# A change to a kernel

A Trainium2 kernel in Tile. Each change is traced through the code before it is run; then its result is given, and at the end why.

## The inputs

From the reference program:

~~~python
D_MODEL = 1024
BATCH = 1
SEQ = 256
DEPTH = 2
N_MIXERS = 3
N_HEADS = 8
HEAD_DIM = D_MODEL // N_HEADS
ROT_DIM = HEAD_DIM // 4
ROPE_THETA = 500000.0
MOBA_BLOCK = 256
MOBA_TOPK = 3
Q_CHUNK = 16
POOL_WINDOWS = (2, 4, 8, 16)
N_POOL_GROUPS = len(POOL_WINDOWS)
POOL_GROUP_DIM = D_MODEL // N_POOL_GROUPS
CONV_WIDTH = 3
D_FF = 4 * D_MODEL
NORM_EPS = 1e-6
NEG_INF = -1e30
CHUNK = 64
N_A_LAYERS = DEPTH // 2
N_B_LAYERS = DEPTH - N_A_LAYERS
MLA_HEADS = 8
Q_LORA = 384
KV_LORA = 256
NOPE_DIM = 128
ROPE_DIM = 64
V_DIM = 128
ROPE_THETA_2 = 10000.0
Q_BLOCK = 128
B_HEADS = 16
B_HEAD_DIM = 64
LEFT_CHUNKS = 8
BAND = (LEFT_CHUNKS + 1) * CHUNK
MAX_REL = 256
REL_TABLE = MAX_REL + CHUNK
D_FF_2 = -(-8 * D_MODEL // (3 * 256)) * 256
EPS = 1e-6
_drawn_inputs = setup_inputs
def setup_inputs(seed=0):
    out = dict(first_inputs(seed))
    for name, value in second_inputs(seed + 1).items():
        if name != "x":
            out[name + "_2"] = value
    return out
def setup_inputs(seed=0):
    import zlib
    import numpy as np
    out = dict(_drawn_inputs(seed))
    spreads = {}
    factors = {'norm_mix': 4.478, 'mla_g_q_2': 4.225, 'b_rel_table_2': 3.767}
    for name, (base, spread) in spreads.items():
        noise = np.random.default_rng([zlib.crc32(name.encode()), seed]).standard_normal(out[name].shape)
        drawn = base * np.exp(spread * noise) if base else spread * noise
        out[name] = __import__('jax').numpy.asarray(drawn.astype(out[name].dtype))
    for name, factor in factors.items():
        out[name] = (out[name] * factor).astype(out[name].dtype)
    return out
~~~

## The kernel

This version passes the check below. Parts that the changes do not touch are left out, as marked.

~~~python
# ... lines 1 to 5 stand in the diff
from concourse import mybir
F32 = mybir.dt.float32
R32 = mybir.dt.float32r
BF = mybir.dt.bfloat16
I32 = mybir.dt.int32
AF = mybir.ActivationFunctionType
OP = mybir.AluOpType
AX = mybir.AxisListType
P = 128
S = 256
D = 1024
KD = D // P
# ... lines 18 to 31 left out
ROWS = {"norm_mlp": (0, 16), "norm_final": (16, 8), "pool_scale": (24, 8), "attn_pre_g_2": (32, 16),
        "attn_post_g_2": (48, 16), "ffn_pre_g_2": (64, 16), "ffn_post_g_2": (80, 16),
        "kv_src_g_2": (96, 8), "mla_g_q_2": (104, 3), "mla_g_kv_2": (107, 2)}
NROWS = 109
# ... lines 36 to 41 stand in the diff
        self.splits = [s if callable(s[0]) else (lambda t, s=s: t[:, s[0], s[1]],) * 2 for s in splits]
        self.raw = self.hi = self.lo = None
class Stream:
    def __init__(self, nc, pool, chunks, n_raw, n_split):
# ... lines 46 to 51 stand in the diff
        c = self.chunks[self.di]
        c.raw = self.pool.tile([P, c.k, c.c], F32, name="raw", tag="raw", bufs=self.n_raw)
        for ks, cs, src in c.parts:
            self.nc.sync.dma_start(c.raw[:, ks, cs], src)
        self.di += 1
    def _split(self):
        c = self.chunks[self.sj]
        if self.ss == 0:
            c.hi = self.pool.tile([P, c.k, c.c], R32, name="hi", tag="hi", bufs=self.n_split)
            c.lo = self.pool.tile([P, c.k, c.c], R32, name="lo", tag="lo", bufs=self.n_split)
        dst, src = c.splits[self.ss]
        hi, lo, raw = dst(c.hi), dst(c.lo), src(c.raw)
        self.nc.scalar.activation(hi, raw, AF.Copy)
        self.nc.vector.tensor_sub(lo, raw, hi.bitcast(F32))
        self.ss += 1
        if self.ss == len(c.splits):
            c.raw = None
            self.ss = 0
# ... lines 70 to 83 stand in the diff
        return c
    def free(self, n=1):
        for c in self.chunks[self.freed:self.freed + n]:
            c.hi = c.lo = None
# ... lines 88 to 94 stand in the diff
        rp = ctx.enter_context(tc.tile_pool(name="rp", bufs=1))
        sp = ctx.enter_context(tc.tile_pool(name="sp", bufs=1))
        pp = ctx.enter_context(tc.tile_pool(name="pp", bufs=1, space=bass.MemoryType.PSUM))
        _body(nc, tc, A, out, cp, wp, rp, sp, pp, probe)
def _chunks(A):
    full = slice(None)
    cs = []
    def add(key, w, k0, k, c0, c, splits=None):
        src = w[k0 * P:(k0 + k) * P, c0:c0 + c].rearrange("(k p) c -> p k c", p=P)
        if splits is None:
            h = (k + 1) // 2
            splits = [(slice(0, h), full), (slice(h, k), full)]
        cs.append(Chunk(key, k, c, [(full, full, src)], splits))
    wqkv = A["attn_w_qkv"][0]
    wr = wqkv.rearrange("(k p) c -> p k c", p=P)
    q4 = [(slice(2 * i, 2 * i + 2), full) for i in range(4)]
    cs.append(Chunk(("wv", 0), 8, 256, [(k, c, wr[:, k, 2048:2304]) for k, c in q4], q4))
    for c in range(1, 4):
        add(("wv", c), wqkv, 0, 8, 2048 + 256 * c, 256)
    for hp in range(4):
        add(("wq", hp), wqkv, 0, 8, 256 * hp, 256)
        add(("wk", hp), wqkv, 0, 8, 1024 + 256 * hp, 256)
    def rows2(key, w, nk):
        for c in range(nk // 2):
            add((key, c), w, 2 * c, 2, 0, 1024)
    rows2("wo", A["attn_w_o"][0], KD)
    def mlp(i):
        for c in range(16):
            add(("up", i, c), A["mlp_w_up"][i], 0, 8, 256 * c, 256)
        for mp in range(4):
            for q in range(4):
                add(("down", i, mp, q), A["mlp_w_down"][i], 8 * q, 8, 256 * mp, 256)
    mlp(0)
    pool = A["pool_w"][0].rearrange("g (k p) c -> p (g k) c", p=P)
    cs.append(Chunk("pool", 8, 256, [(full, full, pool)], [(slice(2 * g, 2 * g + 2), full) for g in range(4)]))
    mlp(1)
    wa = A["mla_w_a_2"][0]
    add(("wa", 0), wa, 0, 8, 384, 256)
    add(("wa", 1), wa, 0, 8, 0, 256)
    war = wa.rearrange("(k p) c -> p k c", p=P)
    cs.append(Chunk(("wa", 2), 8, 256,
# ... lines 136 to 143 stand in the diff
             (lambda t: t[:, :, 256:384].rearrange("p k (h c) -> p k h c", h=2),
              lambda t: t.rearrange("p k (h c) -> p k h c", h=2)[:, :, :, 128:192])])
    rows2("mo", A["mla_w_o_2"][0], KD)
    def ffn_in(i):
        for c in range(11):
            add(("gate", i, c), A["ffn_w_gate_2"][i], 0, 8, 256 * c, 256)
            add(("fup", i, c), A["ffn_w_up_2"][i], 0, 8, 256 * c, 256)
    ffn_in(0)
    rows2("fdown", A["ffn_w_down_2"][0], KF2)
    wkv = A["w_kv_shared_2"]
    for c in range(4):
        add(("bv", c), wkv, 0, 8, 1024 + 256 * c, 256)
    for j in range(4):
        add(("bq", j), A["b_w_q_2"][0], 0, 8, 256 * j, 256)
        add(("bk", j), wkv, 0, 8, 256 * j, 256)
    rows2("bo", A["b_w_o_2"][0], KD)
    ffn_in(1)
    rows2("ldown", A["ffn_w_down_2"][1], KF2)
    return cs
def _body(nc, tc, A, out, cp, wp, rp, sp, pp, probe):
    mm = nc.tensor.matmul
    act = nc.scalar.activation
    tt = nc.vector.tensor_tensor
    stt = nc.vector.scalar_tensor_tensor
# ... lines 168 to 175 left out
    def acc():
        return pp.tile([P, 2, S], F32, name="acc", tag="acc", bufs=4)
# ... lines 178 to 181 left out
    def ch(t):
        return slice(t * P, (t + 1) * P)
    nc.scalar.preload_act_table(AF.Sin)
    ident = cp.tile([P, P], F32, name="ident")
    nc.scalar.dma_start(ident, A["consts"][:, 0:P])
    nmr = cp.tile([16, P], F32, name="nmr")
    nc.scalar.dma_start(nmr, A["norm_mix"].rearrange("l (k c) -> (l k) c", c=P))
    x_tok = R([P, 2, D], name="x_tok")
    for hf, q in ((0, nc.sync), (1, nc.scalar)):
        for t in range(2):
            hs = slice(512 * hf, 512 * hf + 512)
            q.dma_start(x_tok[:, t, hs], A["x"][0, ch(t), hs])
    st = Stream(nc, wp, _chunks(A), 4, 3)
    for _ in range(4):
        st.dma()
    cst = cp.tile([P, 2 * P + 4], F32, name="cst")
    nc.gpsimd.dma_start(cst, A["consts"][:, P:NC_COLS])
    tab = R([P, 6, S], name="tab1")
    cos2 = cp.tile([P, S], F32, name="cos2")
    sin2 = cp.tile([P, S], F32, name="sin2")
    rope_t = ((tab[:32, 0], tab[:32, 1]), (cos2, sin2))
    def load_pos(i):
# ... lines 204 to 215 stand in the diff
    nc.vector.memset(nhalf, -0.5)
    mone = cp.tile([P, 2], F32, name="mone")
    nc.vector.memset(mone, -1.0)
    xT = cp.tile([P, KD, S], F32, name="xT")
# ... lines 220 to 222 left out
    def flush():
        while evq and not hold[0]:
            evq.popleft()()
    def advance(point):
        for th in list(threads):
            if th[1] != point:
                continue
            if th[2] > 1:
                th[2] -= 1
                continue
            try:
                w = next(th[0])
# ... lines 235 to 237 left out
    def both():
        advance("pre")
        flush()
        advance("post")
        flush()
    def step(f, evac=None, pump=2):
        f()
        advance("pre")
        if pump:
            st.pump(1)
        if evac is not None:
            evq.append(evac)
        flush()
# ... lines 251 to 256 stand in the diff
        while threads:
            both()
    def mmA(ps, c, X, wk, xk, ms, first, last=False, cols=None):
        n = len(wk)
        for i in range(n):
            for p, (w, x) in enumerate(((c.hi, X[0]), (c.lo, X[0]), (c.hi, X[1]))):
                for j, m in enumerate(ms):
                    mm(ps[:, m], w[:, wk[i], cols[j] if cols else ch(m)], x[:, xk[i], :],
                       start=first and i == 0 and j == 0 and p == 0,
                       stop=last and i == n - 1 and p == 2, skip_group_check=True)
    def mmB(outs, c, X, wk, xk, first, last=False, cols=slice(None), ts=(0, 1), each=False):
        n = len(wk)
# ... lines 269 to 280 stand in the diff
            mm(ps[:, col + t:col + t + 1], s1[:, ch(t)], ones, start=True, stop=True, skip_group_check=True)
    def rsqrt(o, v):
        nc.gpsimd.tensor_tensor(o, v, nhalf[:, :v.shape[-1]], op=OP.pow)
    def small(n):
        return sp.tile([P, n], F32, name="small", tag="small", bufs=16)
    def r_cols(Ssum):
        ps = ptile()
        sum_cols(ps, 0, Ssum)
        v = small(2)
        nc.vector.tensor_scalar(v, ps[:, 0:2], 1.0 / D, EPS, op0=OP.mult, op1=OP.add)
        r = small(2)
        rsqrt(r, v)
        return r
    def bcast(cols, dst, eng="act"):
        n = cols.shape[-1]
# ... lines 296 to 307 left out
    def rchain(Ssum, res):
        Ssum.total()
        yield "post"
        r = r_cols(Ssum)
        yield "post"
        rb = rb_tile()
        bcast(r, rb)
        res["r"], res["rb"] = r, rb
        hold[0] = False
    class Sum:
# ... lines 318 to 320 left out
        def add(self, src, a, b, scale=None, last=False):
            kw = {} if scale is None else {"scale": scale}
            if self.t is None:
                self.t = sp.tile([P, 2, S], F32, name="ssum", tag="ssum", bufs=3)
            if not any(self.have[a:b]):
                act(self.t[:, a:b], src, AF.Square, **kw)
            else:
                assert all(self.have[a:b])
                q = w2()
                act(q[:, a:b], src, AF.Square, **kw)
                e = nc.vector if last else nc.gpsimd
                e.tensor_tensor(self.t[:, a:b], self.t[:, a:b], q[:, a:b], op=OP.add)
            for i in range(a, b):
                self.have[i] = True
        def total(self):
            if self.have[1]:
                tt(self.t[:, 0], self.t[:, 0], self.t[:, 1], OP.add)
                self.have[1] = False
# ... lines 339 to 341 left out
    def res_evac(c, ps, X, g, Ssum, a, b, scale=None):
        xs = xT[:, 2 * c + a:2 * c + b, :]
        tt(xs, ps[:, a:b], xs, OP.add)
        for m in range(2 * c + a, 2 * c + b):
            split_to(X[0][:, m], X[1][:, m], xT[:, m], g[:, m:m + 1])
        Ssum.add(xs, a, b)
    ps = ptile()
    nc.tensor.transpose(ps[:, :16], nmr, ident[:16, :16])
    gm = cp.tile([P, 16], F32, name="gm")
# ... lines 351 to 379 stand in the diff
        kk = w1()[:n]
# ... lines 381 to 387 stand in the diff
        nc.vector.tensor_scalar(kk, kk, MAGIC, None, op0=OP.subtract)
        yield "pre"
        for cc in (C1, C2, C3):
            stt(ang, kk, -cc, ang, op0=OP.mult, op1=OP.add)
        yield "pre"
        nc.vector.tensor_scalar(ang, ang, PI_SAFE, -PI_SAFE, op0=OP.min, op1=OP.max)
        stt(kk, ang, -1.0, ang, op0=OP.mult, op1=OP.max)
        nc.vector.tensor_scalar(kk, kk, -1.0, math.pi / 2, op0=OP.mult, op1=OP.add)
        yield "pre"
        act(sin, ang, AF.Sin)
        act(cos, kk, AF.Sin)
        yield "post"
        nc.vector.tensor_scalar(sin, sin, sgn, None, op0=OP.mult)
    tabs = {}
    identb = cp.tile([P, P], BF, name="identb")
    trib = cp.tile([P, P], BF, name="trib")
    blkb = cp.tile([P, P], BF, name="blkb")
# ... lines 405 to 415 stand in the diff
        ak, aq, bk, bq = tab[:, 2], tab[:, 3], tab[:32, 4], tab[:32, 5]
        nc.vector.tensor_copy(ak, rb[:, 0])
        tt(ak[:32], rb[:32, 0], cos, OP.mult)
        tt(bk, rb[:32, 0], sin, OP.mult)
# ... lines 420 to 422 left out
        yield "post"
        p2 = ptile()
        nc.tensor.transpose(p2[:, :NROWS], rows[:NROWS], ident[:NROWS, :NROWS])
        nc.vector.tensor_copy(cols[:, :NROWS], p2[:, :NROWS])
        f0, p0 = ROWS["norm_final"][0], ROWS["attn_pre_g_2"][0]
        tt(ga, cols[:, f0:f0 + KD], cols[:, p0:p0 + KD], OP.mult)
    def gcol(name, layer=0):
        r0 = ROWS[name][0] + KD * layer
        return cols[:, r0:r0 + KD]
    spawn(setup(), "pre", 2)
# ... lines 433 to 442 left out
    def neg_max(s):
        m = small(2)
        nc.vector.tensor_reduce(m[:, 0:1], s[:, 0:128], AX.X, OP.max, negate=True)
        nc.vector.tensor_reduce(m[:, 1:2], s[:, 128:384], AX.X, OP.max, negate=True)
        return m
    def p_transposed(p):
        pt = ptile()
        for i in range(3):
            nc.tensor.transpose(pt[:, ch(i)], p[:, ch(i)], ident)
        pT = scr("pT", [P, 384], bufs=2)
        act(pT, pt[:, :384], AF.Copy)
        return pT
    def pv(o, pT, v, cs):
        mm(o, v[:, 0, cs], pT[:, 0:256], start=True, stop=False, skip_group_check=True)
        mm(o[:, 128:256], v[:, 1, cs], pT[:, 256:384], start=False, stop=True, skip_group_check=True)
    def scores(s, pairs, mask):
        for q0, n, k in ((0, 128, 0), (128, 256, 128)):
            for i, (q, kk) in enumerate(pairs):
                mm(s[:, k:k + n], q[:, q0:q0 + 128], kk[:, :n], start=(i == 0),
# ... lines 462 to 468 stand in the diff
        yield "pre"
# ... lines 470 to 476 stand in the diff
        pv(o[:, :S], pT, v, cs)
        act(O[0][:, h], o[:, :S], AF.Copy)
        tt(O[1][:, h], o[:, :S], O[0][:, h].bitcast(F32), OP.subtract)
        done.add(h)
    def wait_for(ready, k):
        while k not in ready:
            assert threads
            both()
    def proj_features(key, O, ready, evac):
        bs = [acc() for _ in range(4)]
        for c in range(3):
            w = st.next((key, c))
            for kk in range(2):
                k = 2 * c + kk
                wait_for(ready, k)
                def f():
                    for i, b in enumerate(bs):
                        mmA(b, w, O, [kk], [k], [0, 1], k == 0, cols=[ch(2 * i), ch(2 * i + 1)])
# ... lines 495 to 497 left out
        for k in (6, 7):
            wait_for(ready, k)
# ... lines 500 to 504 left out
    def full(b):
        return b.rearrange("p a s -> p (a s)")
    def proj_tokens(key, get, nk, ready, after, tail=1):
        bs = [[full(acc()) for _ in range(2)] for _ in range(2)]
        def f(w, ks, outs, first, last):
            for i, k in enumerate(ks):
                X_, xk = get(k)
                for p_, (w_, x_) in enumerate(((w.hi, X_[0]), (w.lo, X_[0]), (w.hi, X_[1]))):
                    for t, n in outs:
                        mm(bs[t][n], x_[:, xk, ch(t)], w_[:, k % 2, 512 * n:512 * n + 512],
                           start=first and i == 0 and p_ == 0, stop=last and i == len(ks) - 1 and p_ == 2,
                           skip_group_check=True)
        nch = nk // 2
        al = [(t, n) for t in range(2) for n in range(2)]
        for c in range(nch - tail):
            w = st.next((key, c))
            for k in (2 * c, 2 * c + 1):
                if ready is not None:
                    wait_for(ready, k)
                step(lambda: f(w, [k], al, k == 0, False))
            st.free()
        if ready is not None:
# ... lines 527 to 532 stand in the diff
                     (lambda t=t: after(t, n, bs[t])) if c == nch - 1 else None, pump=0 if t else 2)
        st.free(tail)
        flush()
    v = R([P, 2, D], name="v")
    qT = R([P, KD, S], name="qT")
    kT = R([P, KD, S], name="kT")
    O = (R([P, KD, S], R32, "oh"), R([P, KD, S], R32, "ol"))
    def v_evac(b, c, rc):
# ... lines 541 to 547 stand in the diff
            step(lambda: mmB([b[:, 0], b[:, 1]], w, X, K4[hf], K4[hf], hf == 0, hf == 1),
                 (lambda b=b, c=c: v_evac(b, c, rc1)) if hf else None)
        st.free()
    def rope_evac(b, dst, hp, which):
        a, bb = tabs[which]
        d = dst[:, 2 * hp:2 * hp + 2]
        tt(d, b, a[:, None, :].to_broadcast([P, 2, S]), OP.mult)
        sh = w2()[:32]
        nc.vector.stream_shuffle(sh, b[:32], mask=[(q + 16) % 32 for q in range(32)])
        tt(sh, sh, bb[:, None, :].to_broadcast([32, 2, S]), OP.mult)
        tt(d[:32], d[:32], sh, OP.add)
    ready = set()
    for hp in range(4):
        for key, dst, which in (("wq", qT, "q"), ("wk", kT, "k")):
            w = st.next((key, hp))
            b = acc()
            for hf in range(2):
                step(lambda: mmA(b, w, X, K4[hf], K4[hf], [0, 1], hf == 0, hf == 1),
                     (lambda b=b, dst=dst, which=which: rope_evac(b, dst, hp, which)) if hf else None)
# ... lines 567 to 573 stand in the diff
    proj_features("wo", O, ready, lambda c, b, a, e: res_evac(c, b, X, g, Ss, a, e))
    del v, qT, kT, O
    def dump(name):
        if probe and name in probe:
            nc.sync.dma_start(probe[name], xT)
# ... lines 579 to 581 left out
    def mlp(i, X, Ss, outer, evac_down):
        H = [[R([P, KD, S], R32, n) for _ in range(4)] for n in ("hh", "hl")]
        res = {}
        hold[0] = True
        def up_evac(b, c):
            t = w2()
            stt(t, b, 0.0, bc2(res["rb"]), op0=OP.max, op1=OP.mult)
            q = w2()
            act(q, t, AF.Square)
            hi = H[0][c // 4][:, 2 * (c % 4):2 * (c % 4) + 2]
            lo = H[1][c // 4][:, 2 * (c % 4):2 * (c % 4) + 2]
            act(hi, q, AF.Copy)
# ... lines 594 to 611 stand in the diff
            for hf in range(2):
                step(lambda: mmA(b, w, X, K4[hf], K4[hf], [0, 1], hf == 0, hf == 1),
                     (lambda b=b, c=c: up_evac(b, c)) if hf else None)
# ... lines 615 to 631 stand in the diff
    class NextX:
        def __init__(self):
            self.x = None
        def get(self):
            if self.x is None:
# ... lines 637 to 643 stand in the diff
    mlp(0, X, Ss, None, lambda c, b, a, e: res_evac(c, b, nx.get(), g_pool, Sp, a, e))
    dump("x_mlp0")
    X = nx.get()
    pw = R([P, 4, POOL_T0 + P], name="pw")
# ... lines 648 to 673 stand in the diff
            pool_tile(0)
            pool_tile(1)
# ... lines 676 to 681 stand in the diff
    gf = gcol("norm_final")
    def last_evac(c, b, a, e):
        res_evac(c, b, nx.get(), ga, S0, a, e)
        for m in range(2 * c + a, 2 * c + e):
            S1.add(xT[:, m:m + 1], m % 2, m % 2 + 1, scale=gf[:, m:m + 1])
    mlp(1, X, Ss, pool_outer, last_evac)
    del zt, pw
    dump("x_b1")
    X = nx.get()
    ch_, cl_ = R([P, 5, S], R32, "ch"), R([P, 5, S], R32, "cl")
    CQ = (ch_, cl_)
    Sq, Skv = Sum(), Sum()
    krr = w1()
    krs = w1()
    gq, gkv = cols[:, 104:107], cols[:, 107:109]
    col8 = cp.tile([P, 8], F32, name="col8")
    tab2 = R([P, KD, S], name="tab2")
    rb8 = tab2[:, 0:4]
# ... lines 700 to 719 left out
    def wa_evac(b, c):
        for i in range(2 if c < 2 else 1):
            m = (3 + i, i, 2)[c]
            g_ = gkv[:, i:i + 1] if c == 0 else gq[:, m:m + 1]
# ... lines 724 to 731 left out
    def chain_r(Ssum, width, o, n):
        Ssum.total()
        yield "post"
# ... lines 735 to 737 left out
        tt(u[:, 2:4], col8[:, 2:4], col8[:, 2:4], OP.mult)
        nc.vector.tensor_scalar(u[:, 0:2], ps[:, 0:2], 1.0 / width, None, op0=OP.mult)
        tt(u[:, 0:2], u[:, 0:2], u[:, 2:4], OP.mult)
        nc.vector.tensor_scalar(u[:, 0:2], u[:, 0:2], EPS, None, op0=OP.add)
        rsqrt(u[:, 2:4], u[:, 0:2])
        tt(o, u[:, 2:4], col8[:, 2:4], OP.mult)
        yield "post", n
    def chain_kv():
        yield from chain_r(Skv, 256, col8[:, 4:6], 1)
        bcast(col8[:, 0:6], rb8[:, 0:3])
    def chain_q():
        yield from chain_r(Sq, 384, col8[:, 6:8], 2)
        nc.vector.tensor_scalar(col8[:, 6:8], col8[:, 6:8], SC2, None, op0=OP.mult)
# ... lines 751 to 765 stand in the diff
    for c in range(3):
        w = st.next(("wa", c))
        b = acc()
        for hf in range(2):
            step(lambda: mmA(b, w, X, K4[hf], K4[hf], [0, 1], hf == 0, hf == 1),
                 (lambda b=b, c=c: wa_evac(b, c)) if hf else None)
        if c == 0:
# ... lines 773 to 779 stand in the diff
    qr = R([P, KD, S], name="qr")
    O = (R([P, KD, S], R32, "oh2"), R([P, KD, S], R32, "ol2"))
    for h in range(KD):
        z = slice(64, 128) if h % 2 == 0 else slice(0, 64)
        nc.gpsimd.memset(qr[z, h], 0.0)
    def kn_evac(b, hp):
        tt(kn[:, 2 * hp:2 * hp + 2], b, bc2(rb8[:, 2:3]), OP.mult)
    def v2_evac(b, hp):
        for t in range(2):
            act(v[:, t, 256 * hp:256 * hp + 256], b[:, t], AF.Copy, scale=col8[:, 4 + t:5 + t])
    def qn_evac(b, hp):
        tt(qn[:, 2 * hp:2 * hp + 2], b, bc2(rb8[:, 3:4]), OP.mult)
    def qr_evac(b, hp):
        sw = w1()
        qc = w1()
        for q in range(4):
            act(sw[32 * q:32 * q + 32], b[32 * (q ^ 1):32 * (q ^ 1) + 32, 0], AF.Copy)
        tt(qc, b[:, 0], rq["cq"], OP.mult)
        tt(sw, sw, rq["sq"], OP.mult)
# ... lines 799 to 838 stand in the diff
        def after(t, n, b):
            q = qs[t]
            j = w2().rearrange("p a s -> p (a s)")
            act(j, b[n], AF.Square, accum_out=q[:, n:n + 1])
            if n == 0:
                nc.vector.tensor_scalar(q[:, 2:3], q[:, 0:1], 1.0 / D, EPS, op0=OP.mult, op1=OP.add)
                return
            stt(q[:, 2:3], q[:, 1:2], 1.0 / D, q[:, 2:3], op0=OP.mult, op1=OP.add)
# ... lines 847 to 853 stand in the diff
        def turn(kp):
            b = (ptile() if kp < 2 else stile()).rearrange("p (a s) -> p a s", a=2)
            for t in range(2):
                for i in range(2):
                    nc.tensor.transpose(b[:, i, ch(t)], Y[:, t, ch(2 * kp + i)], ident)
# ... lines 859 to 876 stand in the diff
    def ffn_in(i, X, Y, gp, g):
        H = [[R([P, KD if j < 2 else KF2 - 16, S], R32, n) for j in range(3)] for n in ("fh", "fl")]
        res = {}
        S2 = Sum()
        def gate_evac(b):
            s_ = w2()
            tt(s_, b, bc2(res["rb"]), OP.mult)
            act(s_, s_, AF.Silu)
            res["s"] = s_
        def up_evac(b, c):
            u = w2()
            tt(u, b, bc2(res["rb"]), OP.mult)
            tt(u, u, res["s"], OP.mult)
# ... lines 890 to 896 stand in the diff
                mmA(b, w_, X, [k], [k], [0, 1], k == 0, k == KD - 1)
        post_norm(Y, gp, [(g, X)], S2, per_k)
        st.free(2)
        hold[0] = True
        evq.append(lambda: gate_evac(bs[0]))
        evq.append(lambda: up_evac(bs[1], 0))
        spawn(rchain(S2, res), "pre", 1)
        for c in range(1, 11):
            for key, ev in (("gate", lambda b, c: gate_evac(b)), ("fup", up_evac)):
                w = st.next((key, i, c))
                b = acc()
                for hf in range(2):
                    step(lambda: mmA(b, w, X, K4[hf], K4[hf], [0, 1], hf == 0, hf == 1),
                         (lambda b=b, c=c, ev=ev: ev(b, c)) if hf else None)
                st.free()
# ... lines 912 to 915 left out
    X = new_x()
    H = ffn_in(0, X, Y, gcol("attn_post_g_2", 0), gcol("ffn_pre_g_2", 0))
    dump("x_mla")
    del X, Y
    Y, after = y_rows()
    proj_tokens("fdown", h_get(H), KF2, None, after)
# ... lines 922 to 928 stand in the diff
            mmB([bs[c][:, 0], bs[c][:, 1]], ws[c], XA, [k], [k], k == 0, k == KD - 1)
    post_norm(Y, gcol("ffn_post_g_2", 0), [(gcol("kv_src_g_2"), XA)], S2, bv_k)
    def second_x():
        g_ = gcol("attn_pre_g_2", 1)
        for k in range(KD):
            split_to(XB[0][:, k], XB[1][:, k], xT[:, k], g_[:, k:k + 1])
            if k % 2:
                yield "pre"
    spawn(second_x(), "pre")
    dump("x_l0")
    st.free(2)
    del Y
    res = {}
    hold[0] = True
    v = R([P, 2, D], name="v3")
    def v3_evac(b, c):
        for t in range(2):
            act(v[:, t, 256 * c:256 * c + 256], b[:, t], AF.Copy, scale=res["r"][:, t:t + 1])
# ... lines 947 to 969 left out
        for hf in range(2):
# ... lines 971 to 974 left out
    O = (R([P, KD, S], R32, "oh3"), R([P, KD, S], R32, "ol3"))
# ... lines 976 to 1023 left out
    ready = set()
    for j in range(4):
        for key, Xj, ev in (("bq", XB, q3_evac), ("bk", XA, k3_evac)):
# ... lines 1027 to 1038 left out
    Y, after = y_rows()
    proj_tokens("bo", lambda k: (O, k), KD, ready, after)
    del v, O, T, Tt, Tl, qz, kz
    X = new_x()
# ... lines 1043 to 1045 left out
    H = ffn_in(1, X, Y, gcol("attn_post_g_2", 1), gcol("ffn_pre_g_2", 1))
    dump("x_l1a")
    del X, Y
    xt = R([P, 2, D], name="xt")
    def back():
        for t in range(2):
            for kq in range(2):
                ps = ptile()
                for i in range(4):
                    nc.tensor.transpose(ps[:, ch(i)], xT[:, 4 * kq + i, ch(t)], ident)
                act(xt[:, t, 512 * kq:512 * kq + 512], ps, AF.Copy)
                yield "post"
    spawn(back())
    fg = R([P, 2, D], name="fg")
    qs = [small(4), small(4)]
    def finish(t, n, b):
        q = qs[t]
        ns = slice(512 * n, 512 * n + 512)
        j = w2().rearrange("p a s -> p (a s)")
        act(j, b[n], AF.Square, accum_out=q[:, n:n + 1])
        if n == 0:
            nc.vector.tensor_scalar(q[:, 2:3], q[:, 0:1], 1.0 / D, EPS, op0=OP.mult, op1=OP.add)
            tt(fg[:, t, ns], b[n], gB[:, ns], OP.mult)
            return
# ... lines 1070 to 1079 stand in the diff
        "mlp_w_up", "mlp_w_down", "norm_final", "positions_2", "attn_pre_g_2", "attn_post_g_2",
        "ffn_pre_g_2", "ffn_post_g_2", "ffn_w_gate_2", "ffn_w_up_2", "ffn_w_down_2", "mla_w_a_2",
        "mla_g_q_2", "mla_w_uq_2", "mla_g_kv_2", "mla_w_ukv_2", "mla_w_o_2", "kv_src_g_2",
        "w_kv_shared_2", "b_w_q_2", "b_w_o_2"]
def _consts():
# ... lines 1085 to 1097 left out
    for g, w in enumerate(WINDOWS):
        m = np.zeros((S, S), np.float32)
        for t in range(S):
            lo = max(0, t - w + 1)
# ... lines 1102 to 1123 left out
~~~

## The check

Each version is built for the chip and then run in the instruction-level simulator with its race detector on. The run must end, and the outputs must be finite and agree with the reference within bounds. A version can fail by a data race, a semaphore race, a deadlock, NaN or inf, wrong values, a read of memory that it has not written, or a refusal by the build. The simulator fills memory that was never written with NaN and refuses most reads of bytes that still belong to an earlier tile. Tile gives a tile its slot at its first write; tiles of one tag take their slots in the order in which the code first writes them, while other ready work may be reordered; a deadlock over slots is found when the kernel is built.

## Change 1, to the kernel above

~~~diff
--- before.py
+++ after.py
@@ -1,5 +1,6 @@
 import math
 from collections import deque
+from contextlib import ExitStack
 import numpy as np
 import concourse.bass as bass
 import concourse.tile as tile
@@ -36,6 +37,7 @@
 WINDOWS = (2, 4, 8, 16)
 NC_COLS = 3 * P + 4
 POOL_T0 = P + 16
+MLA_ORDER = (("ukv", 0), ("ukv", 1), ("uq", 0), ("ukv", 2), ("uq", 1), ("ukv", 3), ("uq", 2), ("uq", 3))
 class Chunk:
     def __init__(self, key, k, c, parts, splits):
         self.key, self.k, self.c, self.parts = key, k, c, parts
@@ -46,6 +48,7 @@
         self.nc, self.pool, self.chunks = nc, pool, chunks
         self.n_raw, self.n_split = n_raw, n_split
         self.di = self.sj = self.ss = self.used = self.freed = 0
+        self.stop = None
     def dma(self):
         if self.di >= len(self.chunks):
             return
@@ -70,14 +73,15 @@
             self.sj += 1
             self.dma()
     def pump(self, n):
-        while n > 0 and self.sj < len(self.chunks) and self.sj < self.freed + self.n_split:
+        while (n > 0 and self.sj < len(self.chunks) and self.sj < self.freed + self.n_split
+               and (self.sj, self.ss) != self.stop):
             self._split()
             n -= 1
-    def next(self, key):
+    def next(self, key, part=False):
         j = self.used
         c = self.chunks[j]
         assert c.key == key, (c.key, key)
-        while self.sj <= j:
+        while self.sj <= j and not (part and (self.sj, self.ss) == self.stop):
             assert self.sj < self.freed + self.n_split, key
             self._split()
         self.used += 1
@@ -88,7 +92,6 @@
         self.freed += n
 def build(tc, A, out, probe=None):
     nc = tc.nc
-    from contextlib import ExitStack
     with ExitStack() as ctx:
         cp = ctx.enter_context(tc.tile_pool(name="cp", bufs=1))
         wp = ctx.enter_context(tc.tile_pool(name="wp", bufs=1))
@@ -136,8 +139,10 @@
                     [(full, slice(0, 128), war[:, :, 256:384]), (full, slice(128, 192), war[:, :, 640:704]),
                      (full, slice(192, 256), war[:, :, 640:704])],
                     [(slice(0, 4), full), (slice(4, 8), full)]))
-    for hp in range(4):
-        add(("ukv", hp), A["mla_w_ukv_2"][0], 0, 2, 512 * hp, 512, [(full, full)])
+    for key, hp in MLA_ORDER:
+        if key == "ukv":
+            add(("ukv", hp), A["mla_w_ukv_2"][0], 0, 2, 512 * hp, 512, [(full, full)])
+            continue
         add(("uq", hp), A["mla_w_uq_2"][0], 0, 3, 384 * hp, 384,
             [(lambda t: t[:, :, 0:256].rearrange("p k (h c) -> p k h c", h=2),
               lambda t: t.rearrange("p k (h c) -> p k h c", h=2)[:, :, :, 0:128]),
@@ -204,12 +209,12 @@
         a, dst = A[("positions", "positions_2")[i]], rope_t[i][1]
         nc.gpsimd.dma_start(dst.bitcast(I32), bass.AP(tensor=a.tensor, offset=a.offset,
                                                       ap=[[0, dst.shape[0]], [1, S]]))
+    load_pos(0)
     rows = cp.tile([P, P], F32, name="rows")
     for name, (r0, n) in ROWS.items():
         a = A[name]
         src = a.rearrange("(k c) -> k c", c=P) if len(a.shape) == 1 else a.rearrange("l (k c) -> (l k) c", c=P)
         nc.gpsimd.dma_start(rows[r0:r0 + n], src)
-    load_pos(0)
     ones = cp.tile([P, 1], F32, name="ones")
     nc.vector.memset(ones, 1.0)
     nhalf = cp.tile([P, 4], F32, name="nhalf")
@@ -251,6 +256,11 @@
         advance("post")
         flush()
         st.pump(pump - 1)
+    def pump_after(*ins):
+        with ExitStack() as q:
+            for i in ins:
+                q.enter_context(tc.issue_after(i.ins))
+            st.pump(1)
     def spawn(g, point="post", n=1):
         threads.append([g, point, n])
     def drain():
@@ -269,12 +279,13 @@
         for i in range(n):
             for p, (w, x) in enumerate(((c.hi, X[0]), (c.lo, X[0]), (c.hi, X[1]))):
                 for j, t in enumerate(ts):
-                    mm(outs[t], x[:, xk[i], ch(t)], w[:, wk[i], cols],
-                       start=first and i == 0 and (each or j == 0) and p == 0,
-                       stop=last and i == n - 1 and p == 2, skip_group_check=True)
+                    r = mm(outs[t], x[:, xk[i], ch(t)], w[:, wk[i], cols],
+                           start=first and i == 0 and (each or j == 0) and p == 0,
+                           stop=last and i == n - 1 and p == 2, skip_group_check=True)
+        return r
     def split_to(hi, lo, src, g):
-        act(hi, src, AF.Copy, scale=g)
-        stt(lo, src, g, hi.bitcast(F32), op0=OP.mult, op1=OP.subtract)
+        a = act(hi, src, AF.Copy, scale=g)
+        return a, stt(lo, src, g, hi.bitcast(F32), op0=OP.mult, op1=OP.subtract)
     def sum_cols(ps, col, Ssum):
         s1 = Ssum.total()
         for t in range(2):
@@ -351,29 +362,53 @@
     nc.vector.tensor_copy(gm, ps[:, :16])
     X = new_x()
     xb = []
-    for kp in range(4):
+    def x_turn(kp):
         b = (ptile() if kp < 2 else stile()).rearrange("p (a s) -> p a s", a=2)
         xb.append(b)
         for i in range(2):
             for t in range(2):
                 nc.tensor.transpose(b[:, i, ch(t)], x_tok[:, t, ch(2 * kp + i)], ident)
-        for i in range(2):
-            k = 2 * kp + i
-            split_to(X[0][:, k], X[1][:, k], b[:, i], gm[:, k:k + 1])
-        st.pump(1)
+    def x_split(kp):
+        for k in (2 * kp, 2 * kp + 1):
+            q = split_to(X[0][:, k], X[1][:, k], xb[kp][:, k % 2], gm[:, k:k + 1])
+        return q
+    st.stop = (0, 1)
+    st.pump(1)
+    x_turn(0)
+    x_turn(1)
+    q = x_split(0)
+    st.stop = (0, 2)
+    pump_after(*q)
+    q = x_split(1)
+    w0, b0 = st.next(("wv", 0), part=True), acc()
+    outs0 = [b0[:, 0], b0[:, 1]]
+    m_ = mmB(outs0, w0, X, [0, 1], [0, 1], True)
+    with tc.issue_after(m_.ins):
+        x_turn(2)
+        x_turn(3)
+    st.stop = (0, 3)
+    pump_after(*q)
+    mmB(outs0, w0, X, [2, 3], [2, 3], False)
+    q = x_split(2)
+    st.stop = None
+    pump_after(*q)
+    mmB(outs0, w0, X, [4, 5], [4, 5], False)
+    q = x_split(3)
     ss = small(2)
     junk = R([P, D], name="junk")
-    for kp in range(4):
-        nc.vector.tensor_copy(xT[:, 2 * kp:2 * kp + 2], xb[kp])
-    st.pump(1)
-    for t in range(2):
-        act(junk, x_tok[:, t], AF.Square, accum_out=ss[:, t:t + 1])
+    pump_after(*q)
+    pump_after(*q)
+    with tc.issue_after(q[0].ins), tc.issue_after(q[1].ins):
+        for t in range(2):
+            act(junk, x_tok[:, t], AF.Square, accum_out=ss[:, t:t + 1])
+        for kp in range(4):
+            nc.vector.tensor_copy(xT[:, 2 * kp:2 * kp + 2], xb[kp])
     v0 = small(2)
     nc.vector.tensor_scalar(v0, ss, 1.0 / D, EPS, op0=OP.mult, op1=OP.add)
     rc1 = cp.tile([P, 2], F32, name="rc1")
     rsqrt(rc1, v0)
-    st.pump(1)
-    def rope(col):
+    x_last = q[1]
+    def rope(col, after):
         cos, sin = rope_t[col]
         n = cos.shape[0]
         ang = w1()[:n]
@@ -381,7 +416,8 @@
         pf = cos
         inv = cst[:n, 2 * P + col:2 * P + col + 1]
         sgn = cst[:n, 2 * P + 2 + col:2 * P + 3 + col]
-        nc.vector.tensor_copy(pf, sin.bitcast(I32))
+        with tc.issue_after(after.ins):
+            nc.vector.tensor_copy(pf, sin.bitcast(I32))
         nc.vector.tensor_scalar(ang, pf, inv, None, op0=OP.mult)
         yield "pre"
         nc.vector.tensor_scalar(kk, ang, 1.0 / TWO_PI, MAGIC, op0=OP.mult, op1=OP.add)
@@ -405,11 +441,12 @@
     cols = cp.tile([P, P], F32, name="cols")
     ga = cp.tile([P, KD], F32, name="ga")
     def setup():
-        nc.vector.tensor_copy(identb, ident)
-        nc.vector.tensor_copy(trib, cst[:, 0:P])
-        nc.vector.tensor_copy(blkb, cst[:, P:2 * P])
+        with tc.issue_after(x_last.ins):
+            nc.vector.tensor_copy(identb, ident)
+            nc.vector.tensor_copy(trib, cst[:, 0:P])
+            nc.vector.tensor_copy(blkb, cst[:, P:2 * P])
         cos, sin = rope_t[0]
-        yield from rope(0)
+        yield from rope(0, x_last)
         rb = rb_tile()
         bcast(rc1, rb)
         yield "pre"
@@ -462,7 +499,7 @@
                    stop=(mask is None and i == len(pairs) - 1), skip_group_check=True)
             if mask is not None:
                 mm(s[:, k + n - 128:k + n], identb, mask, start=False, stop=True, skip_group_check=True)
-    def head(pairs, mask, v, cs, O, h, done):
+    def head(pairs, mask, v, cs, O, h, done, late=1):
         s = stile()
         scores(s, pairs, mask)
         m = neg_max(s)
@@ -470,7 +507,7 @@
         p, l = exps(s[:, 0:128], s[:, 128:384], m)
         yield "pre"
         normalize(p, l)
-        yield "post"
+        yield "post", late
         pT = p_transposed(p)
         yield "post"
         o = ptile()
@@ -527,6 +564,8 @@
             for k in range(2 * (nch - tail), nk):
                 wait_for(ready, k)
         ws = [st.next((key, c)) for c in range(nch - tail, nch)]
+        if tail == 1:
+            st.stop = (st.used + 1, 1)
         for t, n in al:
             for c, w in zip(range(nch - tail, nch), ws):
                 step(lambda: f(w, [2 * c, 2 * c + 1], [(t, n)], False, c == nch - 1),
@@ -541,7 +580,9 @@
         for t in range(2):
             act(v[:, t, 256 * c:256 * c + 256], b[:, t], AF.Copy, scale=rc[:, t:t + 1])
     K4 = ([0, 1, 2, 3], [4, 5, 6, 7])
-    for c in range(4):
+    step(lambda: mmB(outs0, w0, X, [6, 7], [6, 7], False, True), lambda: v_evac(b0, 0, rc1))
+    st.free()
+    for c in range(1, 4):
         w = st.next(("wv", c))
         b = acc()
         for hf in range(2):
@@ -567,7 +608,7 @@
             st.free()
         for i in range(2):
             h = 2 * hp + i
-            spawn(head([(qT[:, h], kT[:, h])], trib, v, ch(h), O, h, ready), "post", 1 + i)
+            spawn(head([(qT[:, h], kT[:, h])], trib, v, ch(h), O, h, ready, 1 + (hp==0)), "post", 2 + i)
     X = new_x()
     Ss = Sum()
     g = gcol("norm_mlp", 0)
@@ -594,18 +635,21 @@
             tt(lo, q, hi.bitcast(F32), OP.subtract)
         c0 = 0
         if outer is not None:
-            ws = [st.next(("up", i, 0)), st.next(("up", i, 1))]
+            ws = [st.next(("up", i, 0)), st.next(("up", i, 1), part=True)]
             bs = [acc(), acc()]
             for k in range(KD):
-                outer(k)
+                q = outer(k)
                 for c in range(2):
                     mmA(bs[c], ws[c], X, [k], [k], [0, 1], k == 0, k == KD - 1)
-                st.pump(1 if k % 2 else 0)
+                if k == 1:
+                    st.stop = None
+                if k in (1, 4, 6):
+                    pump_after(*q)
             st.free(2)
             for c in range(2):
                 evq.append(lambda c=c: up_evac(bs[c], c))
             c0 = 2
-        spawn(rchain(Ss, res), "pre", 2)
+        spawn(rchain(Ss, res), "pre", 2 + (i == 0))
         for c in range(c0, 16):
             w = st.next(("up", i, c))
             b = acc()
@@ -615,17 +659,19 @@
             st.free()
         flush()
         for mp in range(4):
-            b = acc()
+            bs = [acc(), acc()] if mp == 3 else [acc()] * 2
+            b = bs[0]
             for q in range(4):
                 w = st.next(("down", i, mp, q))
                 Hq = (H[0][q], H[1][q])
                 if mp == 3 and q == 3:
                     for m in range(2):
-                        step(lambda: mmA(b, w, Hq, list(range(8)), list(range(8)), [m], False, True),
-                             lambda b=b, m=m: evac_down(3, b, m, m + 1))
+                        step(lambda: mmA(bs[m], w, Hq, list(range(8)), list(range(8)), [m], False, True),
+                             lambda b=bs[m], m=m: evac_down(3, b, m, m + 1))
                 else:
                     for hf in range(2):
-                        step(lambda: mmA(b, w, Hq, K4[hf], K4[hf], [0, 1], q == 0 and hf == 0, q == 3 and hf == 1),
+                        step(lambda: [mmA(bs[m[0]], w, Hq, K4[hf], K4[hf], m, q == 0 and hf == 0, q == 3 and hf == 1)
+                                      for m in (([0], [1]) if mp == 3 else ([0, 1],))],
                              (lambda b=b, mp=mp: evac_down(mp, b, 0, 2)) if hf and q == 3 else None)
                 st.free()
         flush()
@@ -637,7 +683,7 @@
                 self.x = new_x()
             return self.x
     load_pos(1)
-    spawn(rope(1), "pre", 12)
+    spawn(rope(1, x_last), "pre", 12)
     nx = NextX()
     Sp = Sum()
     g_pool = gm[:, 8:16]
@@ -648,26 +694,33 @@
     nc.gpsimd.dma_start(pw, A["poolmat"].rearrange("p (g c) -> p g c", g=4))
     zt = R([P, 2, D], name="zt")
     w = st.next("pool")
+    st.stop = (st.used + 1, 1)
     zb = [acc() for _ in range(4)]
     for gi in range(4):
         mmB([zb[gi][:, 0], zb[gi][:, 1]], w, X, [2 * gi, 2 * gi + 1], [2 * gi, 2 * gi + 1], True, True)
-        st.pump(1)
+        st.pump(1 if gi < 2 else 0)
+        if gi == 2:
+            rp_ = r_cols(Sp)
     st.free()
-    rp_ = r_cols(Sp)
     for gi in range(4):
         for t in range(2):
-            act(zt[:, t, 256 * gi:256 * gi + 256], zb[gi][:, t], AF.Copy, scale=rp_[:, t:t + 1])
+            z = zt[:, t, 256 * gi:256 * gi + 256]
+            if t and gi < 2:
+                nc.vector.tensor_scalar(z, zb[gi][:, t], rp_[:, t:t + 1], None, op0=OP.mult)
+            else:
+                act(z, zb[gi][:, t], AF.Copy, scale=rp_[:, t:t + 1])
     ls = gcol("pool_scale")
     X = new_x()
     Ss = Sum()
     g1 = gcol("norm_mlp", 1)
+    queue = [None]
     def pool_tile(m):
         gi = m // 2
         b = ptile()
         mm(b[:, :POOL_T0], zt[:, 0, ch(m)], pw[:, gi, :POOL_T0], start=True, stop=False, skip_group_check=True)
         mm(b[:, P:S], zt[:, 1, ch(m)], pw[:, gi, POOL_T0:], start=False, stop=True, skip_group_check=True)
         stt(xT[:, m], b[:, :S], ls[:, m:m + 1], xT[:, m], op0=OP.mult, op1=OP.add)
-        split_to(X[0][:, m], X[1][:, m], xT[:, m], g1[:, m:m + 1])
+        queue[0] = split_to(X[0][:, m], X[1][:, m], xT[:, m], g1[:, m:m + 1])
         Ss.add(xT[:, m:m + 1], m % 2, m % 2 + 1)
     def pool_outer(k):
         if k == 0:
@@ -676,6 +729,7 @@
             pool_tile(2)
         elif k + 2 < KD:
             pool_tile(k + 2)
+        return queue[0]
     nx = NextX()
     S0, S1 = Sum(), None
     S1 = Sum()
@@ -751,15 +805,17 @@
         bcast(col8[:, 6:8], rb8[:, 3:4])
         tt(rq["cq"], cos2, rb8[:, 3], OP.mult)
         tt(rq["sq"], sin2, rb8[:, 3], OP.mult)
+        rq["done"] = True
         hold[0] = False
         yield "pre"
         tt(krr, krr, cos2, OP.mult)
         tt(krs, krs, sin2, OP.mult)
         tt(krr, krr, krs, OP.add)
-        tt(krr, krr, rb8[:, 1], OP.mult)
+        last = tt(krr, krr, rb8[:, 1], OP.mult)
         yield "pre"
         for k in range(KD):
-            stt(xT[:, k], xT[:, k], gf[:, k:k + 1], rb8[:, 0], op0=OP.mult, op1=OP.mult)
+            with tc.issue_after(last.ins):
+                stt(xT[:, k], xT[:, k], gf[:, k:k + 1], rb8[:, 0], op0=OP.mult, op1=OP.mult)
             if k % 2:
                 yield "pre"
     rq = {"kr": krr, "cq": tab2[:, 6], "sq": tab2[:, 7]}
@@ -773,7 +829,7 @@
             spawn(chain_kv(), "pre", 2)
         st.free()
     del X
-    spawn(chain_q(), "pre")
+    spawn(chain_q(), "pre", 2)
     v = R([P, 2, D], name="v2")
     kn = R([P, KD, S], name="kn")
     qn = R([P, KD, S], name="qn")
@@ -799,40 +855,44 @@
         for i in range(2):
             z = slice(64 * i, 64 * i + 64)
             tt(qr[z, 2 * hp + i], qc[z], sw[z], OP.add)
-    ready = set()
-    for hp in range(4):
+    def up_kv(hp):
         w = st.next(("ukv", hp))
         wv = [w_.rearrange("p k (h c) -> p k h c", h=2) for w_ in (w.hi, w.lo)]
         wv = type("W", (), {"hi": wv[0][:, :, :, 128:256], "lo": wv[1][:, :, :, 128:256]})()
         bk_, bv_ = acc(), acc()
-        def f1():
+        def f():
             mmA(bk_, w, CQ, [0, 1], [3, 4], [0, 1], True, True, cols=[slice(0, 128), slice(256, 384)])
             for i in range(2):
                 for t in range(2):
                     for p_, (a_, x_) in enumerate(((wv.hi, ch_), (wv.hi, cl_), (wv.lo, ch_))):
                         mm(bv_[:, t], x_[:, 3 + i, ch(t)], a_[:, i], start=(i == 0 and t == 0 and p_ == 0),
                            stop=(i == 1 and p_ == 2), skip_group_check=True)
-        def e1(bk_=bk_, bv_=bv_, hp=hp):
+        def e():
             kn_evac(bk_, hp)
             v2_evac(bv_, hp)
-        step(f1, e1)
+        step(f, e)
         st.free()
-        wq_ = st.next(("uq", hp))
+    def up_q(hp):
+        w = st.next(("uq", hp))
         bq_, br_ = acc(), acc()
-        def f2():
-            mmA(bq_, wq_, CQ, [0, 1, 2], [0, 1, 2], [0, 1], True, True)
-            mmA(br_, wq_, CQ, [0, 1, 2], [0, 1, 2], [0], True, True, cols=[slice(256, 384)])
-        def e2(bq_=bq_, br_=br_, hp=hp):
+        def f():
+            mmA(bq_, w, CQ, [0, 1, 2], [0, 1, 2], [0, 1], True, True)
+            mmA(br_, w, CQ, [0, 1, 2], [0, 1, 2], [0], True, True, cols=[slice(256, 384)])
+        def e():
             qn_evac(bq_, hp)
             qr_evac(br_, hp)
-        if hp == 0:
+        if hp == 0 and "done" not in rq:
             hold[0] = True
-        step(f2, e2)
+        step(f, e)
         st.free()
         for i in range(2):
             h = 2 * hp + i
             spawn(head([(qn[:, h], kn[:, h]), (qr[:, h], rq["kr"])], blkb, v, ch(h), O, h, ready), "post",
-                  1 + i + (2 if hp == 0 else 0))
+                  1)
+    ready = set()
+    for key, hp in MLA_ORDER:
+        (up_kv if key == "ukv" else up_q)(hp)
+    Y_act = [None]
     def y_rows():
         Y = R([P, 2, D], name="Y")
         qs = [small(4), small(4)]
@@ -847,7 +907,7 @@
             rsqrt(q[:, 3:4], q[:, 2:3])
             for h in range(2):
                 hs = slice(256 * h, 256 * h + 256)
-                act(Y[:, t, hs], b[0][:, hs], AF.Copy, scale=q[:, 3:4])
+                Y_act[0] = act(Y[:, t, hs], b[0][:, hs], AF.Copy, scale=q[:, 3:4])
             nc.vector.tensor_scalar(Y[:, t, 512:1024], b[1], q[:, 3:4], None, op0=OP.mult)
         return Y, after
     def post_norm(Y, gp, ops, S2, per_k):
@@ -859,18 +919,21 @@
             return b
         bs = [turn(0), turn(1)]
         def res(k):
-            stt(xT[:, k], bs[k // 2][:, k % 2], gp[:, k:k + 1], xT[:, k], op0=OP.mult, op1=OP.add)
-        res(0)
+            return stt(xT[:, k], bs[k // 2][:, k % 2], gp[:, k:k + 1], xT[:, k], op0=OP.mult, op1=OP.add)
+        first = res(0)
         for k in range(KD):
             if k + 1 < KD:
                 res(k + 1)
             for g_, X_ in ops:
-                split_to(X_[0][:, k], X_[1][:, k], xT[:, k], g_[:, k:k + 1])
+                a_, d_ = split_to(X_[0][:, k], X_[1][:, k], xT[:, k], g_[:, k:k + 1])
             S2.add(xT[:, k:k + 1], 0, 1)
             per_k(k)
             if k < 2:
                 bs.append(turn(k + 2))
-            st.pump(1 if k in (3, 5) else 0)
+            if k == 1:
+                st.stop = None
+            if k in (1, 3, 5):
+                pump_after(a_, d_)
     Y, after = y_rows()
     proj_tokens("mo", lambda k: (O, k), KD, ready, after)
     del v, kn, qn, qr, O, ch_, cl_, CQ, tab2, rb8
@@ -890,7 +953,7 @@
             hi, lo = [h[c // 4][:, 2 * (c % 4):2 * (c % 4) + 2] for h in H]
             act(hi, u, AF.Copy)
             tt(lo, u, hi.bitcast(F32), OP.subtract)
-        ws = [st.next(("gate", i, 0)), st.next(("fup", i, 0))]
+        ws = [st.next(("gate", i, 0)), st.next(("fup", i, 0), part=True)]
         bs = [acc(), acc()]
         def per_k(k):
             for w_, b in zip(ws, bs):
@@ -922,7 +985,7 @@
     del H
     XA, XB = new_x(), new_x()
     S2 = Sum()
-    ws = [st.next(("bv", 0)), st.next(("bv", 1))]
+    ws = [st.next(("bv", 0)), st.next(("bv", 1), part=True)]
     bs = [acc(), acc()]
     def bv_k(k):
         for c in range(2):
@@ -1070,10 +1133,9 @@
         stt(q[:, 2:3], q[:, 1:2], 1.0 / D, q[:, 2:3], op0=OP.mult, op1=OP.add)
         rsqrt(q[:, 3:4], q[:, 2:3])
         tt(fg[:, t, ns], b[n], gB[:, ns], OP.mult)
-        for m in range(2):
-            ns = slice(512 * m, 512 * m + 512)
+        for dq, ns in ((nc.sync, slice(0, 384)), (nc.scalar, slice(384, 768)), (nc.sync, slice(768, 1024))):
             stt(xt[:, t, ns], fg[:, t, ns], q[:, 3:4], xt[:, t, ns], op0=OP.mult, op1=OP.add)
-            nc.sync.dma_start(out[0, ch(t), ns], xt[:, t, ns])
+            dq.dma_start(out[0, ch(t), ns], xt[:, t, ns])
     proj_tokens("ldown", h_get(H), KF2, None, finish, tail=3)
     assert not threads
 _INS = ["x", "positions", "norm_mix", "norm_mlp", "attn_w_qkv", "attn_w_o", "pool_w", "pool_scale",
~~~

### Trace

1. The diff in order, neighbouring hunks taken together.
   - Top: `ExitStack` moves to the module level and `MLA_ORDER` is added.
   - Stream: `self.stop`; `pump` and `next(..., part=True)` halt at (chunk, split) `stop`.
   - `_chunks`: the ukv/uq chunks follow `MLA_ORDER`.
   - `load_pos(0)` moves ahead of the `rows` loads (gpsimd queue).
   - `pump_after` is new; `mmB` and `split_to` return instructions.
   - Prologue: `x_turn`/`x_split`, chunk ("wv",0) used in parts, `b0` from tag acc.
   - `rope(col, after)` and `setup` gain ordering edges.
   - `head(..., late=1)`; `proj_tokens` sets `st.stop`; the wv loop starts at 1; the first heads get new counts.
   - mlp: part chunk, rchain count, two acc banks for mp 3.
   - Pool: `stop`, earlier `r_cols(Sp)`, some zt evacuations on VectorE, `queue`.
   - MLA: `rq["done"]`, chain_q count 2, `up_kv`/`up_q`, heads spawned with count 1.
   - `Y_act`, `post_norm` pumping, part chunks for fup and bv 1, output DMAs in three pieces on two queues.

2. Prologue: does any `mmB` read a weight split not yet written? Chunk 0 has four splits of two k each.
   - `stop=(0,1)` with `pump(1)` leaves (0,1), so k 0-1 are written. `stop=(0,2)` and `pump_after` leave (0,2), k 0-3.
   - `next(("wv",0), part=True)` finds (0,2)==stop and returns.
   - `mmB [0,1]` comes after that. The pump to (0,3) precedes `mmB [2,3]`, and with `stop = None` the fourth split precedes `mmB [4,5]`.
   - X is written in step: x_split(0), (1), (2), (3) stand ahead of k 0-1, 2-3, 4-5 and 6-7.
   - `start` is true only in the first call (`True`), so bank `b0` is cleared once; the closing call with [6,7] has `first=False`. The Trainium skill says a `first_mm` matmul clears the written bits of its whole bank in the quadrants it writes, so one start for both halves is the needed form. Closed.

3. Can the new edges close a cycle? The transposes of x_turn(2) and (3) wait behind `m_`. `m_` needs x_split(0) and the first split, and x_split(1) needs x_turn(1), issued earlier. Every `issue_after` names an instruction already traced, and no earlier one depends on the later. The xT copies still read `xb` before another ptile or stile is taken. No cycle.

4. Part chunks: in `proj_tokens` with tail 1, `st.stop = (st.used + 1, 1)`. Let `used` be u after the last chunk is taken.
   - The first `next` finishes u; the second halts at (u+1,1), leaving k 0-3 of fup or bv 1 split. If pumping had already passed that point, the chunk is whole.
   - `post_norm` clears `stop` and pumps at k == 1, with sj = u+1 < freed + 3 = u+3, so k 4-7 are written before `per_k(4)`.
   - The pool does the same for ("up",1,1): cleared and pumped at k == 1, read at k = 4. Closed by `if k in (1, 4, 6): pump_after(*q)`.

5. mlp mp == 3: `bs` is two banks. For m = [0] and [1], `mmA` is called with j == 0, so each bank gets its own start at q 0, hf 0. Evacuation reads `bs[m][:, m:m+1]`, the half written. The queued `lambda c=c: up_evac(bs[c], c)` looks `bs` up late, but rchain with count 2 lifts the hold in the third step after its spawn, far before `bs` is rebound. With count 3 in mlp(0), the hold ends in step 4, with two accs live of four. Closed.

6. zt on VectorE: one PSUM input, SBUF output and a [P,1] scalar; legal. `r_cols(Sp)` comes after the `flush()` at mlp's end, so `Sp` is complete. The final DMAs cover 0-384, 384-768 and 768-1024, each following its `stt`. These hold.

7. MLA order. How far is chain_q when uq 0 arrives? `step` runs f, `advance("pre")`, appends evac, `flush()`, `advance("post")`, `flush()`. `advance` decrements while `th[2] > 1`. The lines that store a yielded count are left out; a pair such as `"post", n` is taken as setting point and count, the only use these yields can have.
   - Spawn: chain_q at pre, count 2.
   - Step ukv 0: pre 2→1. Evacuated at once.
   - Step ukv 1: pre runs `Ssum.total()`, yields post. Then post runs the column sums and ends at `yield "post", n` with n = 2.
   - uq 0: `"done" not in rq`, so `hold[0] = True`. Its f runs, `e` is appended, the flush is held, and post takes chain_q 2→1. `e`, which holds `qn_evac(bq_, 0)` and `qr_evac(br_, 0)`, stays in evq.
   - `spawn(head(...), "post", 1)` for h = 0 and 1, behind chain_q in `threads`.

8. Next step, ukv 2. Its f runs; its evac is appended behind uq 0's and held. Accs live are 2 + 2 = 4 of 4, which fits. Then `advance("post")` walks `list(threads)` once.
   - chain_q, count 1, runs: it writes `rq["cq"]` and `rq["sq"]`, sets done and `hold[0] = False`, then yields "pre".
   - In the same walk head 0 has count 1, so it starts. Its first lines are `s = stile()` and `scores(s, pairs, mask)`, with pairs `(qn[:, 0], kn[:, 0])` and `(qr[:, 0], rq["kr"])`. Head 1 follows likewise.
   - Only after the walk does `flush()` emit uq 0's `e`.

   Does anything write `qn[:, 0]` before this? `qn = R([P, KD, S], name="qn")` has one writer, `qn_evac`, and its first call is the one still queued. No memset covers qn; the memsets touch only half of each qr head. kn was written by ukv 0's evacuation.

9. Could thread order save it? If heads came first in the walk they would read even earlier. Could `wait_for` or `hold` stop a head? `hold` gates `flush` only, not `advance`. The removed text `1 + i + (2 if hp == 0 else 0)` gave head 0 count 3, and that delay covered the held evacuation. With count 1 it is gone. For hp 1 to 3 the evac is flushed inside its own step, so count 1 suffices there.

10. Consequence: Tile takes dependencies in program order, so the score matmuls of heads 0 and 1 cannot wait for a write traced later. They read qn bytes nobody has written under that tile, before it even has a slot by a first write. The rotary kr tail in chain_q, `tt(krr, krr, rb8[:, 1], OP.mult)`, also comes after its `yield "pre"`, so `rq["kr"]` is read unfinished too.

11. Weighing: the prologue, part chunks and bank split close. The head start in step ukv 2 is fixed by trace order, so it holds on every schedule. The forecast is a read of never-written memory in qn; a refusal at build, or NaN reported downstream, is the lesser alternative.

Verdict before the run: it reads memory that it has not written, or goes out of bounds (chance of passing: 5 in 100).

### Result

The version read memory that it had not written, or went out of bounds.

~~~text
RuntimeError: Attempt to read data for sbuf tensor qn_5795 (id: 483) accessed memory that's potentially conflicting with
  - hh_3499 (line 174, 
~~~

## Trying a fix

Steps 8 to 10 found it: `qn_5795` is `qn`, read by heads 0 and 1 before `qn_evac`; `hh_3499` is an earlier `hh` tile. Line 174 and 483 belong to the cut message. Count 2 for `hp == 0` also waits for `krr`; later pairs keep 1.

~~~diff
--- before.py
+++ after.py
@@ -889,5 +889,5 @@
             h = 2 * hp + i
             spawn(head([(qn[:, h], kn[:, h]), (qr[:, h], rq["kr"])], blkb, v, ch(h), O, h, ready), "post",
-                  1)
+                  1 + (hp == 0))
     ready = set()
     for key, hp in MLA_ORDER:
~~~

In step ukv 2 the two heads only count down, and the flush after the walk writes `qn` and `qr`. In step uq 1 the pre walk finishes `krr`, then the post walk starts the heads. Heads 2 and 3 now follow one step later, the spacing heads 4 to 7 already have, so slots likely suffice. The remaining risk is a second fault that this early stop hid, such as a race or a slot deadlock in untested parts. Chance of passing: 82 in 100.

The patched version passed the check.

The run confirms that one more count lets both heads of pair 0 start after the held evacuation and the `krr` tail; the patched version was not run on a chip. This cures the fault. It gives up the start of heads 0 and 1 in step ukv 2, one step earlier, and keeps `MLA_ORDER`. The other pairs keep count 1, and no other printed place needs mending. The passing run covers the prologue and pumping hunks together and tests none of them alone.

## Why change 1 failed

The deciding rule comes from the code: `hold` gates `flush` and not `advance`, so trace order puts the read ahead of its only write, and no later write can be waited for. Before change 1, `1 + i + (2 if hp == 0 else 0)` gave counts 3 and 4. For `rq["kr"]` the rule is the same: a reader must be traced after the last write of `krr`.

A chip would be harmed (not run): the matmul would take old `hh` data as queries.

The trace in hindsight. The forecast was right. Step 8 decided it: the `advance("post")` walk frees the hold and starts head 0 before `flush()`. Steps 7 to 10 hold. Step 7 took the meaning of a yielded pair from left-out lines and said so; the results agree with that reading.

The second fault, in step 10, is `rq["kr"]` read before its rotary tail. It is read from the code; the printed message does not report it. The patched version does not have it: the "pre" walk of step uq 1 traces that tail, and the heads start in the "post" walk after it.

To carry over. When a change lowers a spawn count or reorders steps around a held evacuation queue, walk `advance` and `flush` step by step and check that each consumer thread starts after the evacuation that writes its operand has been emitted, not merely queued.
